# A change to a kernel

A Trainium2 kernel in raw Bass. Each change is traced through the code before it is run; then its result is given, and at the end why.

## The inputs

From the reference program:

~~~python
D_MODEL = 1024
BATCH = 1
SEQ = 512
DEPTH = 1
N_BRANCH = 4
MIX_WIDTH = D_MODEL // N_BRANCH
EPS = 1e-6
Q_BLOCK = 128
A_HEAD_DIM = 64
A_HEADS = MIX_WIDTH // A_HEAD_DIM
IDX_HEADS = 8
IDX_DIM = 32
TOPK_MAX = 256
POOL_WINDOWS = (2, 4, 8, 16)
POOL_GROUPS = len(POOL_WINDOWS)
POOL_GROUP_DIM = MIX_WIDTH // POOL_GROUPS
GMLP_CHUNK = 128
GMLP_GROUPS = 4
GMLP_GROUP_DIM = MIX_WIDTH // GMLP_GROUPS
SB_HEAD_DIM = 64
SB_HEADS = MIX_WIDTH // SB_HEAD_DIM
D_FF = ((8 * D_MODEL + 3 * 256 - 1) // (3 * 256)) * 256
SPLIT_SIZES = (
    MIX_WIDTH, MIX_WIDTH, MIX_WIDTH,
    IDX_HEADS * IDX_DIM,
    IDX_DIM,
    IDX_HEADS,
    MIX_WIDTH,
    MIX_WIDTH, MIX_WIDTH,
    MIX_WIDTH, MIX_WIDTH, MIX_WIDTH,
    N_BRANCH * D_MODEL,
)
D_IN = sum(SPLIT_SIZES)
kernel_name = "hybrid_gated_dsa_pool_gmlp_stickbreak"
_drawn_inputs = setup_inputs
def setup_inputs(seed: int = 0) -> dict:
    key = jax.random.key(seed)
    ks = jax.random.split(key, 17)
    f32 = jnp.float32
    def nrm(k, shape, s):
        return jax.random.normal(k, shape, f32) * s
    return {
        "x": nrm(ks[0], (BATCH, SEQ, D_MODEL), 1.0),
        "mix_norm": 1.0 + nrm(ks[1], (DEPTH, D_MODEL), 0.05),
        "w_in": nrm(ks[2], (DEPTH, D_MODEL, D_IN), D_MODEL ** -0.5),
        "attn_q_norm": 1.0 + nrm(ks[3], (DEPTH, A_HEAD_DIM), 0.05),
        "attn_k_norm": 1.0 + nrm(ks[4], (DEPTH, A_HEAD_DIM), 0.05),
        "pool_w": nrm(ks[5], (DEPTH, POOL_GROUPS, POOL_GROUP_DIM, POOL_GROUP_DIM), POOL_GROUP_DIM ** -0.5),
        "pool_scale": 1.0 + nrm(ks[6], (DEPTH, MIX_WIDTH), 0.05),
        "gmlp_norm": 1.0 + nrm(ks[7], (DEPTH, MIX_WIDTH), 0.05),
        "gmlp_w_s": nrm(ks[8], (DEPTH, GMLP_GROUPS, GMLP_CHUNK, GMLP_CHUNK), GMLP_CHUNK ** -0.5),
        "gmlp_b": 1.0 + nrm(ks[9], (DEPTH, GMLP_GROUPS, GMLP_CHUNK), 0.1),
        "w_branch": nrm(ks[10], (DEPTH, N_BRANCH, MIX_WIDTH, D_MODEL), MIX_WIDTH ** -0.5),
        "w_out": nrm(ks[11], (DEPTH, D_MODEL, D_MODEL), D_MODEL ** -0.5),
        "ffn_norm": 1.0 + nrm(ks[12], (DEPTH, D_MODEL), 0.05),
        "w_ffn_gate": nrm(ks[13], (DEPTH, D_MODEL, D_FF), D_MODEL ** -0.5),
        "w_ffn_up": nrm(ks[14], (DEPTH, D_MODEL, D_FF), D_MODEL ** -0.5),
        "w_ffn_down": nrm(ks[15], (DEPTH, D_FF, D_MODEL), D_FF ** -0.5),
    }
def setup_inputs(seed=0):
    import zlib
    import numpy as np
    out = dict(_drawn_inputs(seed))
    spreads = {}
    factors = {'attn_q_norm': 8.0,
     'attn_k_norm': 8.0,
     'gmlp_norm': 5.109,
     'pool_scale': 3.996,
     'gmlp_b': 2.821,
     'ffn_norm': 3.755}
    for name, (base, spread) in spreads.items():
        noise = np.random.default_rng([zlib.crc32(name.encode()), seed]).standard_normal(out[name].shape)
        drawn = base * np.exp(spread * noise) if base else spread * noise
        out[name] = __import__('jax').numpy.asarray(drawn.astype(out[name].dtype))
    for name, factor in factors.items():
        out[name] = (out[name] * factor).astype(out[name].dtype)
    return out
~~~

## The kernel

This version passes the check below. Parts that the changes do not touch are left out, as marked.

~~~python
import itertools
from contextlib import ExitStack
import concourse.bass as bass
from concourse import mybir
ALU = mybir.AluOpType
ACT = mybir.ActivationFunctionType
AX = mybir.AxisListType
F32 = mybir.dt.float32
F32R = mybir.dt.float32r
BF16 = mybir.dt.bfloat16
P = 128
EPS = 1e-6
# ... lines 13 to 23 left out
def hybrid_layer(nc, x, mix_norm, w_in, attn_q_norm, attn_k_norm, pool_w, pool_scale, gmlp_norm,
                 gmlp_w_s, gmlp_b, w_branch, w_out, ffn_norm, w_ffn_gate, w_ffn_up, w_ffn_down, out):
    _, SEQ, D = x.shape
# ... lines 27 to 29 left out
    KT = D // P
    MT = MIX // P
    CW = 256
    CT = CW // P
    CHUNK = KT * CW
    HALF = D // 2
    KC = CHUNK // HALF
# ... lines 37 to 51 left out
    chunks.append(("toks", in_cols(w_in, col["sv"]), KT, CW, "sv"))
    BRANCHES = (2, 1, 3, 0)
    O_SET = (0, 1, 2, 0)
    for m, n in enumerate(BRANCHES):
# ... lines 56 to 58 left out
        for q in range(D // CW):
            chunks.append(("rows", in_cols(w_in, col["gl"] + n * D + q * CW), KT, CW, ("gate", m, q)))
# ... lines 61 to 74 left out
    PAIRS = [D_FF // CW // 2, (D_FF // CW + 1) // 2]
# ... lines 76 to 78 left out
    for part, pairs in enumerate(PAIRS):
        part_at.append(len(chunks))
        for i in range(pairs):
            for w in (w_ffn_gate, w_ffn_up):
                chunks.append(("ffn", in_cols(w, (part * PAIRS[0] + i) * CW), KT, CW, None))
# ... lines 84 to 86 left out
    QT = KC
    assert PAIRS[0] * CT == 2 * QT + CT and PAIRS[1] * CT == 3 * QT and QT * HALF == CHUNK
    DOWN = len(chunks)
    def down_block(stage, k0, half, n=QT):
        r0 = (stage * FF_PART + k0) * P
        return w_ffn_down[0, r0:r0 + n * P, half * HALF:(half + 1) * HALF].rearrange("(k p) d -> p k d", p=P)
    FIRST_DOWN = down_at[0]
    F11, FLEFT, F21, FT2, FT3, FT1, FT4, F22, FRIGHT = range(FIRST_DOWN, FIRST_DOWN + 9)
    chunks[F11] = ("down", down_block(0, 0, 0), QT, HALF, None)
# ... lines 96 to 98 left out
    DOWN_SRC = {DB11: down_block(1, 0, 0), DB21: down_block(1, QT, 0), DPL: down_block(1, 2 * QT, 0),
                DPR: down_block(1, 2 * QT, 1)}
    for c in range(DOWN, DOWN + 9):
        chunks.append(("down", DOWN_SRC.get(c), QT, HALF, None))
    NC = len(chunks)
    DOWN_UNITS = (((F11, "A11", (6, 7), True), (FLEFT, "plain1", (2, 3), False), (F21, "A12", (2, 3), False),
                   (FT2, "S2", (6, 7), False), (FLEFT, "plain2", (0, 1), False), (FT3, "S3", (4, 5), True),
                   (FT1, "S1", (6, 7), False), (FT4, "A22", (0, 1), False), (F22, "S4", (4, 5), False),
                   (FRIGHT, "plain2", (6, 7), False), (FRIGHT, "plain1", (4, 5), False)),
                  ((DB11, "A11", (6, 7), True), (DB21, "A12", (2, 3), False), (DPL, "plain1", (2, 3), False),
                   (DT2, "S2", (6, 7), False), (DPL, "plain2", (0, 1), False), (DT3, "S3", (4, 5), True),
                   (DT1, "S1", (6, 7), False), (DPR, "plain2", (6, 7), False), (DPR, "plain1", (4, 5), False),
                   (DT4, "A22", (0, 1), False), (DB22, "S4", (4, 5), False)))
    UNITS = len(DOWN_UNITS[0])
    def unit_tile(stage, n, t):
# ... lines 114 to 120 stand in the diff
        return c // 2 + 1 - (4 if c > FIRST_DOWN else 0)
    PLAIN = [MIXER_CHUNKS, MIXER_CHUNKS + 1]
    for c in PLAIN:
        chunks[c] = ("plain",) + chunks[c][1:]
    WINO = [c for c in range(NC) if chunks[c][0] == "ffn"]
    wino_index = {c: m for m, c in enumerate(WINO)}
    fill_at, f = [], 0
    for kind, _, _, cols, _ in chunks:
        fill_at.append(f)
        f += {"rows": cols // P, "toks": 2, "proj": KT, "acc": 0, "plain": CT, "ffn": 0, "down": 0}[kind]
    fill_at.append(f)
    QUAD = KT // 2 * P
    W_COLS = 14 * QUAD
    A11, A12, A22, S3, S2, S1, S4 = range(7)
# ... lines 135 to 138 left out
    def w_at(c):
        if c in PAIR_AT:
            return PAIR_AT[c] * CHUNK
        if c < MIXER_CHUNKS:
            return c % 2 * CHUNK
# ... lines 144 to 149 left out
        at = PLAIN[0] if c in PLAIN else max(d for d in down_at if d <= c)
# ... lines 151 to 159 left out
    with ExitStack() as ctx:
        top = [(nc.sbuf_base + 63) // 64 * 64]
        def place(name, shape, dt=F32, at=None):
            size = 4
            for n in shape[1:]:
                size *= n
            if at is None:
                at = top[0]
                top[0] += (size + 63) // 64 * 64
            return nc.alloc_sbuf_tensor_at(name, shape, dt, offset=at)
        def sem(name):
            return ctx.enter_context(nc.semaphore(name))
        KB = 1024
        VECS = KT + 2 * MT + 2
        NORMS = 2 * TT * HEADS + TT
        X0 = top[0]
        x_sb = place("x_sb", [P, TT, D])
        gv = place("gv", [P, TT, MIX], at=X0)
        gu = place("gu", [P, MT, SEQ], at=X0 + 4 * KB)
        mixed = place("mixed", [P, MT, SEQ], at=X0 + 8 * KB)
        f22 = place("f22", [P, CHUNK], at=X0)
        f21 = place("f21", [P, CHUNK], at=X0 + 8 * KB)
# ... lines 182 to 188 stand in the diff
        top[0] -= (W_COLS - 2 * CHUNK) * 4
        L0 = top[0]
        gates = place("gates", [P, KT, SEQ])
        branch = place("branch", [P, KT, SEQ], at=L0)
# ... lines 193 to 196 left out
        act_junk2 = place("act_junk2", [P, 2, D], at=L0 + 20 * KB)
        qk = place("qk", [P, 2, TT, MIX], at=L0 + 48 * KB)
        iq_hi = place("iq_hi", [P, 2, SEQ], F32R, at=L0 + 32 * KB)
        iq_lo = place("iq_lo", [P, 2, SEQ], F32R, at=L0 + 36 * KB)
        sq_tmp = place("sq_tmp", [P, TT, MIX], at=L0 + 8 * KB)
        PW = PAD + SEQ
        pin = place("pin", [P, MT, PW], at=L0 + 12 * KB)
        s2 = place("s2", [P, MT, PW], at=L0 + 12 * KB + 8 * PW)
        s4 = place("s4", [P, MT, PW], at=L0 + 12 * KB + 16 * PW)
        s8 = place("s8", [P, 1, PW], at=L0 + 12 * KB + 24 * PW)
        s16 = place("s16", [P, 1, PW], at=L0 + 12 * KB + 28 * PW)
        A0 = L0 + (W_COLS - 2 * CHUNK) * 4
        h2 = place("h2", [P, TT, D], at=A0)
        ffn_gain = place("ffn_gain", [P, D], at=A0 + 16 * KB)
        h2T = place("h2T", [P, KT, SEQ // 2], at=A0 + 20 * KB)
# ... lines 212 to 215 left out
        TWO = top[0]
        two = place("two", [P, 2, SEQ])
        assert A0 + 2 * HIDDEN * SEQ * 4 <= top[0]
        w_hi = place("w_hi", [P, W_COLS], F32R)
        top[0] -= (W_COLS - 2 * CHUNK) * 4
        qT = place("qT", [P, MT, SEQ])
        kT = place("kT", [P, MT, SEQ])
        AV = top[0]
# ... lines 224 to 231 left out
        q_lo = place("q_lo", [P, HEADS, SEQ], F32R, at=X0 + 8 * KB)
        stick_sum = place("stick_sum", [P, SEQ], at=TWO)
        T0 = top[0]
# ... lines 235 to 239 left out
        S0 = top[0]
# ... lines 241 to 243 left out
        relu = place("relu", [P, 4, SEQ], at=S0 + 8 * KB)
# ... lines 245 to 254 left out
        top[0] = S0 + 16 * KB
# ... lines 256 to 260 left out
        top[0] = SV0 + TT * HEADS * P * 4 - 4 * (SEQ - P)
# ... lines 262 to 294 left out
        A_BLOCK = {"A11": (slice(0, QT), T1ST), "A21": (slice(0, QT), T2ND), "A12": (slice(QT, 2 * QT), T1ST),
# ... lines 296 to 300 left out
        def block_of(t, name):
            ks, toks = A_BLOCK[name]
# ... lines 303 to 314 left out
                    "S1": (block_of(a_hi, "A12"), two_tiles(a_hi)), "S2": (block_of(a_hi, "A11"), two_tiles(a_lo)),
# ... lines 316 to 322 left out
            return {"S1": two_tiles(a_top), "S2": two_tiles(a_sum), "S3": block_of(a_sum, "A21"),
                    "S4": block_of(a_sum, "A12")}[name]
# ... lines 325 to 360 left out
        S = {n: sem(n) for n in names}
# ... lines 362 to 402 left out
        def _(sp):
            def load_x(t):
                sp.dma_start(x_sb[:, t, :], x[0, t * P:(t + 1) * P, :]).then_inc(x_ready[t], 16)
            def load(c):
                _, src, nk, cols, _ = chunks[c]
# ... lines 408 to 448 left out
            sp.wait_ge(lo_ready, F11)
# ... lines 450 to 566 left out
        def _(act):
# ... lines 568 to 573 left out
            def split(c):
                n = chunks[c][2] * chunks[c][3]
                act.wait_ge(raw_ready[c % 2], 16 * raw_count(c))
                if before_at(c) is not None:
                    wait_used(act, before_at(c))
                nact.activation(w_hi[:, w_at(c):w_at(c) + n], raw[:, c % 2, 0:n], ACT.Copy).then_inc(hi_ready, 1)
# ... lines 580 to 609 left out
            def split_first(second):
                n = chunks[0][2] * chunks[0][3] // 2
                part = slice(n * second, n * (second + 1))
                nact.activation(w_hi[:, part], raw[:, 0, part], ACT.Copy).then_inc(hi_ready if second else S["first_hi"], 1)
            def h_high(half):
                cols = slice(half * SEQ // 2, (half + 1) * SEQ // 2)
# ... lines 616 to 834 left out
            for c in range(MIXER_CHUNKS):
                late = chunks[c][0] == "proj" and chunks[c][4] > 0
                if AK < c + 1 < MIXER_CHUNKS and not split_early(c + 1) and not late:
                    split(c + 1)
# ... lines 839 to 842 left out
                if split_early(c + 2):
                    split(c + 2)
# ... lines 845 to 847 left out
                        stack_high(queries, src, lambda x: slice(x, HEADS, 2), 1.0)
                if chunks[c][4] == ("gate", N_BRANCH - 1, D // CW - 1):
                    merged_high(KT - 1)
                slot(c)
            def h2_high(t):
# ... lines 853 to 859 stand in the diff
                for half in range(2):
                    act.wait_ge(S["h2_lo_ready"], 2 * t + half + 1)
                    ks = slice(half * KT // 2, (half + 1) * KT // 2)
                    nact.activation(h2T[:, ks, t * P:(t + 1) * P],
                                    bank[4 + 2 * (t % 2) + half][:, :].rearrange("p (k t) -> p k t", t=P), ACT.Copy)\
# ... lines 865 to 873 left out
            split(MIXER_CHUNKS)
# ... lines 875 to 890 left out
            split(PLAIN[1])
            def wino_split(c, step):
                m = wino_index[c]
                if step == 0:
                    act.wait_ge(raw_ready[c % 2], 16 * raw_count(c))
                    wait_used(act, before_at(c))
                    nact.activation(quad(w_hi, c, A11, 2), raw[:, c % 2, :].rearrange("p (k c) -> p k c", c=CW)[:, :, 0:P],
                                    ACT.Copy).then_inc(S["quad_hi_ready"], 1)
                elif step == 1:
                    nact.activation(quad(w_hi, c, A22), raw_quad(c, 1, 1), ACT.Copy).then_inc(hi_ready, 1)
                elif step == 2:
                    act.wait_ge(S["sum_made"], 4 * m + 3)
                    nact.activation(quad(w_hi, c, S3, 2), quad(w_sum, c, S3, 2), ACT.Copy)                        .then_inc(S["quad_hi_ready"], 1)
                else:
                    act.wait_ge(S["sum_made"], 4 * m + 4)
                    nact.activation(quad(w_hi, c, S1, 2), quad(w_sum, c, S1, 2), ACT.Copy)                        .then_inc(S["quad_hi_ready"], 1)
            def split_ahead(c, *steps):
# ... lines 908 to 910 left out
                elif c < NC and 0 in steps:
                    split(c)
# ... lines 913 to 916 left out
            def hidden_high(pair, j, taken_so_far):
                n = hidden_tile(pair, j)
                toks = T1ST if n < QT else slice(0, SEQ)
                act.wait_ge(S["up_taken"], taken_so_far)
                nact.activation(a_hi[:, n, toks], a_sum[:, n, toks], ACT.Copy).then_inc(S["a_hi_ready"], 1)
# ... lines 922 to 924 left out
            def block_split(c):
                wait_used(act, before_at(c), c in (F21, DB21))
                nact.activation(w_hi[:, w_at(c):w_at(c) + w_size(c)], weights_of(c), ACT.Copy).then_inc(hi_ready, 1)
            def sum_high(stage, name, made):
                act.wait_ge(S["s_made"], 4 * stage + made)
                nact.activation(a_parts(stage, name)[0], a_whole(stage, name), ACT.Copy).then_inc(S["s_hi_ready"], 1)
            def seed(stage, n, t, to):
                act.wait_ge(S["down_tile"], unit_tile(stage, n, t))
# ... lines 933 to 972 left out
            for c in WINO:
                m = wino_index[c]
                pair, up = pair_of(c)
                f0, f1, first, last = wino_bank[up]
                act.wait_ge(S["product_done"], 7 * m + 1)
                act.wait_ge(S["up_taken" if up else "gate_taken"], CT * pair)
                nact.activation(f0[:, T1ST], first[:, T1ST], ACT.Copy).then_inc(S["c11_seeded"], 1)
# ... lines 980 to 992 left out
                nact.activation(f0[:, T2ND], first[:, T1ST], ACT.Copy).then_inc(S["c12_seeded"], 1)
# ... lines 994 to 1040 left out
        def _(dve):
# ... lines 1042 to 1047 left out
            def split(c):
                n = chunks[c][2] * chunks[c][3]
                dve.wait_ge(hi_ready, c + 1)
                at = slice(w_at(c), w_at(c) + n)
                vec.tensor_tensor(w_lo[:, at], raw[:, c % 2, 0:n], w_hi[:, at].bitcast(F32), ALU.subtract)\
                    .then_inc(lo_ready, 1)
# ... lines 1054 to 1091 left out
            def h_low(half, ks):
                cols = slice(half * SEQ // 2, (half + 1) * SEQ // 2)
                for k in ks:
                    n = half * KT + k
                    dve.wait_ge(S["h_hi_ready"], n + 1)
                    vec.scalar_tensor_tensor(out=h_lo[:, k, cols], in0=bank[3 + n % 5][:, 0:SEQ // 2],
                                             scalar=vcol[:, MIXN + k:MIXN + k + 1], in1=h_hi[:, k, cols].bitcast(F32),
                                             op0=ALU.mult, op1=ALU.subtract).then_inc(S["h_lo_ready"], 1)
            normed(0)
            FIRST = chunks[0][2] * chunks[0][3]
            for at, low in ((slice(0, FIRST // 2), S["first_lo"]), (slice(FIRST // 2, FIRST), lo_ready)):
                dve.wait_ge(hi_ready if low is lo_ready else S["first_hi"], 1)
                vec.tensor_tensor(w_lo[:, at], raw[:, 0, at], w_hi[:, at].bitcast(F32), ALU.subtract).then_inc(low, 1)
# ... lines 1105 to 1179 left out
            def gate_mixed():
# ... lines 1181 to 1190 left out
                for i in range(MT):
                    dve.wait_ge(S["o_hi_ready"], i + 1)
                    vec.tensor_tensor(o_lo[:, O_SET[0], i, :], mixed[:, i, :], o_hi[:, O_SET[0], i, :].bitcast(F32),
                                      ALU.subtract).then_inc(S["o_lo_ready"], 1)
            def pool_means():
# ... lines 1196 to 1200 left out
                for g, (s, i, up) in enumerate(tiles):
                    r = slice(64 * up, 64 * up + 64)
                    last = vec.scalar_tensor_tensor(out=s[r, i, PAD:PW], in0=s[r, i, PAD:PW],
# ... lines 1204 to 1227 left out
            def weights_low(h, parts=range(3)):
                for i in parts:
                    a, z = SB_PARTS[i]
                    dve.wait_ge(S["weight_hi_ready"], 3 * h + i + 1)
                    vec.tensor_tensor(weight_lo[:, a:z], bank[2 + 3 * (h % 2) + i][:, 0:z - a],
                                      weight_hi[:, a:z].bitcast(F32), ALU.subtract).then_inc(S["weight_lo_ready"], 1)
# ... lines 1234 to 1238 left out
            def stick_out(h):
                dve.wait_ge(S["o_hi_ready"], O_DONE[1] + h + 1)
                r, _ = head_rows(h)
                vec.tensor_tensor(o_lo[r, O_SET[2], h // 2, :], stick_sum[r, :],
                                  o_hi[r, O_SET[2], h // 2, :].bitcast(F32), ALU.subtract).then_inc(S["o_lo_ready"], 1)
# ... lines 1244 to 1337 left out
            for c in range(MIXER_CHUNKS):
                kind, _, _, _, what = chunks[c]
                if AK < c + 1 < MIXER_CHUNKS and (kind, what) != ("proj", 0) and not split_early(c + 1):
                    split(c + 1)
                if what == "ik":
                    dve.wait_ge(S["ik_hi_ready"], 1)
                    vec.tensor_tensor(ik_stack[64:96, :], bank[0][0:32, :], ik_stack[0:32, :].bitcast(F32),
                                      ALU.subtract).then_inc(taken[0], 1)
                if what == "iq":
                    for j in range(MT):
                        dve.wait_ge(S["iq_hi_ready"], j + 1)
                        b = (fill_at[c] + j) % 2
                        vec.tensor_tensor(iq_lo[:, j, :], bank[2 if j else b][:, :], iq_hi[:, j, :].bitcast(F32),
                                          ALU.subtract).then_inc(taken[b], 1)
# ... lines 1352 to 1363 left out
                if what == "sv":
                    for j in range(2):
# ... lines 1366 to 1368 left out
                        for x in range(2):
                            hi, lo = head_rows(x)
                            ins = vec.tensor_tensor(sv2[:, 2 * j:2 * j + 2, x::2, lo], by_head[:, :, x::2, :],
                                                    sv2[:, 2 * j:2 * j + 2, x::2, hi].bitcast(F32), ALU.subtract)
                        ins.then_inc(taken[b], 1)
                if split_early(c + 2):
                    split(c + 2)
# ... lines 1376 to 1387 left out
                if isinstance(what, tuple) and what[0] == "gate" and what[1] > 0:
# ... lines 1389 to 1395 left out
                        v = x_sb[:, t, (what[0] % 2) * HALF:(what[0] % 2 + 1) * HALF]
                        vec.tensor_tensor(v, v, acc_bank(a)[:, :], ALU.add).then_inc(S["x1_taken"], 1)
                slot(c)
            def h2_low(t):
# ... lines 1400 to 1408 stand in the diff
            link(vec.tensor_scalar(stat[:, 0:TT], sums[:, 0:TT], 1.0 / D, EPS, ALU.mult, ALU.add))
            dve.wait_ge(S["gain_in"], 16)
            def add_half(t):
                dve.wait_ge(S["acc_filled"], TT + t + 1)
# ... lines 1413 to 1442 left out
            def block_sums():
                b11, b21 = h2T[:, 0:KT // 2, :], h2T[:, KT // 2:KT, :]
                dve.wait_ge(S["h2_copied"], 4)
                dve.wait_ge(S["h2_turned"], 2 * TT)
                for t in (0, 1):
                    last = vec.tensor_tensor(t_sum[:, T1, :, t * P:(t + 1) * P], turned(t, 0), b11[:, :, t * P:(t + 1) * P],
                                             ALU.subtract)
                last.then_inc(S["t_made"], 1)
                dve.wait_ge(S["t_made"], 1)
                for t in (0, 1):
                    last = vec.tensor_tensor(t_sum[:, T2, :, t * P:(t + 1) * P], turned(t, 1),
                                             t_sum[:, T1, :, t * P:(t + 1) * P], ALU.subtract)
                last.then_inc(S["t_made"], 1)
                dve.wait_ge(S["t_made"], 2)
                vec.tensor_tensor(t_sum[:, T3], t_sum[:, T2], b11, ALU.subtract).then_inc(S["t_made"], 1)
                vec.tensor_tensor(t_sum[:, T4], b21, t_sum[:, T2], ALU.subtract).then_inc(S["t_made"], 1)
            def t_low(i):
                dve.wait_ge(S["t_hi_ready"], (T3, T2, T1, T4).index(i) + 1)
                vec.tensor_tensor(t_lo[:, i], t_sum[:, i], t_hi[:, i].bitcast(F32), ALU.subtract)\
                    .then_inc(S["t_lo_ready"], 1)
            def weight_sums(c):
                m = wino_index[c]
                s1, s2_, s3, s4_ = (quad(w_sum, c, s).rearrange("p (k c) -> p k c", c=P)
                                    for s in (S1, S2, S3, S4))
# ... lines 1467 to 1469 left out
                vec.tensor_tensor(s3, raw_quad(c, 0, 0), raw_quad(c, 1, 0), ALU.subtract).then_inc(S["sum_made"], 1)
                dve.wait_ge(S["sum_made"], 4 * m + 1)
                vec.tensor_tensor(s2_, s1, raw_quad(c, 0, 0), ALU.subtract).then_inc(S["sum_made"], 1)
                dve.wait_ge(S["sum_made"], 4 * m + 3)
                vec.tensor_tensor(s4_, raw_quad(c, 0, 1), s2_, ALU.subtract).then_inc(S["sum_made"], 1)
            def weight_lows(c, step):
                m = wino_index[c]
                if step == 0:
                    dve.wait_ge(S["quad_hi_ready"], 3 * m + 1)
                    vec.tensor_tensor(quad(w_lo, c, A11, 2).rearrange("p (k c) -> p k c", c=P),
                                      raw[:, c % 2, :].rearrange("p (k c) -> p k c", c=CW)[:, :, 0:P],
                                      quad(w_hi, c, A11, 2).bitcast(F32).rearrange("p (k c) -> p k c", c=P), ALU.subtract)                        .then_inc(S["quad_lo_ready"], 1)
                elif step == 1:
                    dve.wait_ge(hi_ready, c + 1)
                    vec.tensor_tensor(quad(w_lo, c, A22).rearrange("p (k c) -> p k c", c=P), raw_quad(c, 1, 1),
                                      quad(w_hi, c, A22).bitcast(F32).rearrange("p (k c) -> p k c", c=P), ALU.subtract)                        .then_inc(lo_ready, 1)
                else:
# ... lines 1487 to 1489 left out
                    vec.tensor_tensor(quad(w_lo, c, s, 2), quad(w_sum, c, s, 2),
                                      quad(w_hi, c, s, 2).bitcast(F32), ALU.subtract).then_inc(S["quad_lo_ready"], 1)
# ... lines 1492 to 1504 left out
            def hidden_low(pair, j, ready_so_far):
                n = hidden_tile(pair, j)
                dve.wait_ge(S["a_hi_ready"], ready_so_far)
                vec.tensor_tensor(a_lo[:, n, :], a_sum[:, n, :], a_hi[:, n, :].bitcast(F32), ALU.subtract)\
                    .then_inc(S["a_lo_ready"], 1)
            def left_sum(stage, name, a, b, op, made, products=0):
                if products:
                    dve.wait_ge(S["product_done"], 7 * (len(WINO) - 1) + products)
                if made:
                    dve.wait_ge(S["s_made"], 4 * stage + made)
                vec.tensor_tensor(a_whole(stage, name), a_whole(stage, a), a_whole(stage, b), op).then_inc(S["s_made"], 1)
            def left_low(stage, name):
                hi, lo = a_parts(stage, name)
                vec.tensor_tensor(lo, a_whole(stage, name), hi.bitcast(F32), ALU.subtract)\
                    .then_inc(S["part_lo_ready"], 1)
            def block_low(c):
                dve.wait_ge(hi_ready, c + 1)
                at = slice(w_at(c), w_at(c) + w_size(c))
                vec.tensor_tensor(w_lo[:, at], weights_of(c), w_hi[:, at].bitcast(F32), ALU.subtract).then_inc(lo_ready, 1)
            def block_sum(dst, a, b):
                vec.tensor_tensor(dst, a, b, ALU.subtract).then_inc(S["b_sum_made"], 1)
            def add_tile(stage, n, t, token_tile, half, since=0):
                dve.wait_ge(S["down_tile"], unit_tile(stage, n, t))
                dve.wait_ge(S["x1_taken"], X_BASE[stage] + since)
                v = x_sb[:, token_tile, half * HALF:(half + 1) * HALF]
                vec.tensor_tensor(v, v, bank[DOWN_UNITS[stage][n][2][t]][:, :], ALU.add).then_inc(S["x1_taken"], 1)
            def first_down():
                dve.wait_ge(S["f12_in"], 16)
                dve.wait_ge(lo_ready, F11 + 1)
                b11_, b12_, b21_, b22_ = raw[:, F11 % 2, :], raw[:, (F11 + 1) % 2, :], f21[:, :], f22[:, :]
# ... lines 1535 to 1542 left out
                left_low(0, "S2")
# ... lines 1544 to 1550 left out
                left_low(0, "S3")
                dve.wait_ge(S["s_hi_ready"], 3)
                left_low(0, "S1")
                block_low(FT1)
                block_low(FT4)
                left_low(0, "A22")
# ... lines 1557 to 1565 left out
                left_low(0, "S4")
# ... lines 1567 to 1575 left out
            split(PLAIN[1])
# ... lines 1577 to 1583 left out
            t_low(T1)
            split_ahead(WINO[0], 3)
            t_low(T4)
            for c in WINO:
                m = wino_index[c]
# ... lines 1589 to 1601 stand in the diff
                dve.wait_ge(S["product_done"], 7 * m + 3)
                dve.wait_ge(S["seventh_copied"], m + 1)
                dve.wait_ge(S["up_taken" if up else "gate_taken"], CT * pair)
                vec.tensor_tensor(f1[:, T1ST], first[:, T1ST], seventh[:, up, :], ALU.add).then_inc(S["c21_seeded"], 1)
                if m == 0:
                    for j in range(CT):
                        dve.wait_ge(filled, fill_at[PLAIN[1]] + j + 1)
                        hidden(0, j, bank[(fill_at[PLAIN[1]] + j) % 2])
                    split_ahead(c + 1, 0, 1)
                else:
# ... lines 1612 to 1617 stand in the diff
                dve.wait_ge(S["c12_seeded"], m + 1)
                vec.tensor_tensor(f1[:, T2ND], first[:, T1ST], seventh[:, up, :], ALU.add).then_inc(S["c22_ready"], 1)
                if m == 0:
                    split_ahead(c + 1, 2, 3)
                if c == F11 - 2:
                    dve.wait_ge(S["up_taken"], CT * 2 * QT // CT)
                    left_sum(0, "S1", "A21", "A22", ALU.add, 0)
                    left_sum(0, "S2", "S1", "A11", ALU.subtract, 1)
                    left_sum(0, "S3", "A11", "A21", ALU.subtract, 1)
                if c == DOWN - 1:
                    left_sum(1, "S4", "A12", "S2", ALU.subtract, 2, 5)
                if up:
# ... lines 1630 to 1635 left out
                    if pair == PAIRS[0] + QT // CT:
                        dve.wait_ge(S["a_hi_ready"], CT * pair)
                        left_low(1, "A11")
                    if c == F11 - 1:
                        first_down()
                    elif c < DOWN - 1 and hidden_tile(pair, 0) >= 2 * QT:
# ... lines 1642 to 1644 left out
            left_low(1, "A12")
# ... lines 1646 to 1648 left out
            block_sum(b11[:, :], b12[:, :], b11[:, :])
# ... lines 1650 to 1653 left out
            block_sum(weights_of(DT2), b22[:, :], b11[:, :])
# ... lines 1655 to 1657 left out
            left_low(1, "S2")
            block_low(DT2)
            left_sum(1, "S3", "A11", "A21", ALU.subtract, 3, 6)
            dve.wait_ge(S["b_sum_made"], 4 + 2)
            block_sum(b12[:, :], b22[:, :], b12[:, :])
            dve.wait_ge(S["s_hi_ready"], 4 + 3)
            left_low(1, "S3")
# ... lines 1665 to 1667 left out
            left_low(1, "S1")
            dve.wait_ge(S["b21_in"], 16)
            block_sum(b21[:, :], b21[:, :], weights_of(DT2))
            block_low(DT1)
            left_low(1, "A22")
# ... lines 1673 to 1678 left out
            left_low(1, "S4")
# ... lines 1680 to 1686 left out
            for cols in LAST:
                v = x_sb[:, LAST_TILE, cols]
                vec.tensor_tensor(v, v, bank[DOWN_UNITS[1][10][2][1]][:, cols.start - HALF:cols.stop - HALF], ALU.add)\
                    .then_inc(S["last_taken"], 1)
        @block.tensor
        def _(pe):
            mm = nc.tensor.matmul
            def three(dst, l_hi, l_lo, r_hi, r_lo, start, stop):
                mm(dst, l_hi, r_hi, start=start, stop=False)
                mm(dst, l_hi, r_lo, start=False, stop=False)
                return mm(dst, l_lo, r_hi, start=False, stop=stop)
            def take_bank(f):
# ... lines 1699 to 1710 stand in the diff
                for j in range(2):
                    wait_bank(j)
                    for t in range(2):
                        if j or t:
                            between(2 * j + t)
                        rows = slice((2 * j + t) * P, (2 * j + t + 1) * P)
                        for k in range(KT):
                            w = slice(w_at(c) + k * CW, w_at(c) + (k + 1) * CW)
                            last = three(bank[(f0 + j) % 2][:, t * CW:(t + 1) * CW], h_hi[:, k, rows], h_lo[:, k, rows],
                                         w_hi[:, w], w_lo[:, w], k == 0, k == KT - 1)
                    last.then_inc(filled, 1)
            def one_tile(c, t, dst):
                rows = slice(t * P, (t + 1) * P)
                for k in range(KT):
                    w = slice(w_at(c) + k * CW, w_at(c) + (k + 1) * CW)
                    last = three(dst, h_hi[:, k, rows], h_lo[:, k, rows], w_hi[:, w], w_lo[:, w], k == 0, k == KT - 1)
                return last
            def pair_tile(c, t, dst, halfway=lambda: None):
                rows = slice(t * P, (t + 1) * P)
                for k in range(KT):
                    if k == KT // 2:
                        halfway()
                    last = three(dst, h_hi[:, k, rows], h_lo[:, k, rows], pair_weights(w_hi, c, k), pair_weights(w_lo, c, k),
                                 k == 0, k == KT - 1)
                return last
            def pair_chunk(c, between):
# ... lines 1737 to 1746 left out
                for j in range(2):
                    b = take_bank(f + j)
                    if j == c - AVAL:
                        one_tile(c, 0, b[:, 0:CW])
                        between(1 if c == AVAL else 2)
                        one_tile(c, 1, b[:, CW:2 * CW]).then_inc(filled, 1)
# ... lines 1753 to 1760 left out
            def proj_chunk(c, m):
                pe.wait_ge(S["o_lo_ready"], O_DONE[m])
                for d in range(KT):
                    b = take_bank(fill_at[c] + d)
                    for k in range(MT):
                        w = slice(w_at(c) + k * D + d * P, w_at(c) + k * D + (d + 1) * P)
                        last = three(b[:, :], w_hi[:, w], w_lo[:, w], o_hi[:, O_SET[m], k, :],
                                     o_lo[:, O_SET[m], k, :], k == 0, k == MT - 1)
                    last.then_inc(filled, 1)
            def acc_chunk(c, l_hi, l_lo):
                _, _, nk, _, (group, k0, first, last_) = chunks[c]
# ... lines 1772 to 1805 left out
            def first_chunks():
# ... lines 1807 to 1810 left out
                for half in range(2):
                    cols = slice(half * SEQ // 2, (half + 1) * SEQ // 2)
# ... lines 1813 to 1996 left out
            for c in range(1, MIXER_CHUNKS - 2):
                kind, _, _, cols, what = chunks[c]
# ... lines 1999 to 2003 left out
                if kind == "rows":
                    rows_chunk(c, cols, lambda j: take_bank(fill_at[c] + j))
# ... lines 2006 to 2025 left out
            for pair in range(0, TT, 2):
                for c in range(MIXER_CHUNKS - 2, MIXER_CHUNKS):
# ... lines 2028 to 2030 left out
                    for t in (pair, pair + 1):
# ... lines 2032 to 2034 left out
                        for k in range(KC):
                            w = slice(w_at(c) + k * HALF, w_at(c) + (k + 1) * HALF)
                            last = three(acc_bank(TT + t)[:, :], mg_hi[:, k0 + k, rows], mg_lo[:, k0 + k, rows],
                                         w_hi[:, w], w_lo[:, w], k0 + k == 0, k0 + k == KT - 1)
# ... lines 2039 to 2046 left out
            first = PLAIN[0]
            pe.wait_ge(hi_ready, first + 1)
            pe.wait_ge(lo_ready, first + 1)
            for half in range(2):
                cols = slice(half * SEQ // 2, (half + 1) * SEQ // 2)
                pe.wait_ge(S["h2_lo_ready"], TT * (half + 1) - 1)
                for j in range(CT):
                    b = take_bank(fill_at[first] + j)
                    for k in range(KT):
# ... lines 2056 to 2062 stand in the diff
                        elif (half, j, k) == (0, 1, 2):
                            turn_h2(3)
                    if half == 1:
                        last.then_inc(filled, 1)
            pe.wait_ge(hi_ready, first + 2)
            pe.wait_ge(lo_ready, first + 2)
# ... lines 2069 to 2075 stand in the diff
                m = wino_index[c]
                _, up = pair_of(c)
                f0, f1, one, seven = wino_bank[up]
                def product(dst, s, of_h, begin):
                    for k in range(KT // 2):
                        at = w_at(c) + s * QUAD + k * P
# ... lines 2082 to 2088 stand in the diff
                        ins = mm(dst, l_lo, r_hi, start=False, stop=k == KT // 2 - 1, skip_group_check=True)
                    ins.then_inc(S["product_done"], 1)
                T1, T2, T3, T4 = range(4)
                pe.wait_ge(S["quad_hi_ready"], 3 * m + 1)
                pe.wait_ge(S["quad_lo_ready"], 3 * m + 1)
# ... lines 2094 to 2100 left out
                product(one[:, T1ST], A11, B11, True)
# ... lines 2102 to 2104 left out
                product(seven[:, T1ST], S3, T3, True)
                pe.wait_ge(S["c11_seeded"], m + 1)
                pe.wait_ge(S["t_lo_ready"], 2)
                product(one[:, T1ST], S2, T2, False)
                product(f0[:, T1ST], A12, B21, False)
# ... lines 2110 to 2113 left out
                product(one[:, T1ST], S1, T1, False)
                pe.wait_ge(hi_ready, c + 1)
                pe.wait_ge(lo_ready, c + 1)
                product(f1[:, T1ST], A22, T4, False)
                pe.wait_ge(S["c12_seeded"], m + 1)
                product(f0[:, T2ND], S4, B22, False)
            SEEDED = ({1: 1, 2: 1, 4: 3, 8: 5, 9: 5}, {1: 1, 4: 3, 7: 5, 8: 5})
            def down_stage(stage, products):
                for n, (c, name, banks, anew) in enumerate(DOWN_UNITS[stage]):
# ... lines 2123 to 2130 stand in the diff
                        for s in ("seventh_copied", "c12_seeded", "c22_ready"):
                            pe.wait_ge(S[s], products - (1 if n == 0 else 0))
                    l_hi, l_lo = a_parts(stage, name)
                    for t in range(2):
                        if n in SEEDED[stage]:
                            pe.wait_ge(S["down_seeded"], 6 * stage + SEEDED[stage][n] + t)
                        rows = slice(t * P, (t + 1) * P)
                        for k in range(tiles):
                            if c in (DPL, FLEFT) and k >= tiles - CT:
                                pe.wait_ge(S["a_lo_ready"], CT * stage + k + 1)
                            w = slice(w_at(c) + k * HALF, w_at(c) + (k + 1) * HALF)
                            mm(bank[banks[t]][:, :], l_hi[:, k, rows], w_hi[:, w], start=anew and k == 0, stop=False,
                               skip_group_check=True)
                            mm(bank[banks[t]][:, :], l_hi[:, k, rows], w_lo[:, w], start=False, stop=False,
                               skip_group_check=True)
                            ins = mm(bank[banks[t]][:, :], l_lo[:, k, rows], w_hi[:, w], start=False,
                                     stop=k == tiles - 1, skip_group_check=True)
                        ins.then_inc(S["down_tile"], 1)
            for c in WINO:
                wino_chunk(c)
                if c == F11 - 1:
# ... lines 2152 to 2171 left out
~~~

## The check

Each version is built for the chip and then run in the instruction-level simulator with its race detector on. The run must end, and the outputs must be finite and agree with the reference within bounds. A version can fail by a data race, a semaphore race, a deadlock, NaN or inf, wrong values, a read of memory that it has not written, or a refusal by the build. The simulator fills memory that was never written with NaN and refuses most reads of bytes that still belong to an earlier tile. The race detector takes semaphore waits and drains, with what follows from them, as order. Queue order serves between TensorE's matmuls and transposes, except in the row-tile case below; on another engine it does not order a compute instruction's write after an earlier compute instruction's read, whatever the distance. It also counts as data races, when nothing orders them, two engines on one PSUM bank and 32-partition quadrant, reads included; two matmuls from different row tiles of one tiling mode into one bank and quadrant; and two Pool instructions in which different Q7 cores both read or both write the same 16 partitions, the cores being counted from each operand's start partition. A wait on an engine's compute instruction covers its earlier compute instructions. Most reads of SBUF or PSUM bytes last written under another tensor's name are refused, padding included.

## Change 1, to the kernel above

~~~diff
--- before.py
+++ after.py
@@ -114,7 +114,8 @@
         return 2 * UNITS * stage + 2 * n + t + 1
     LAST_UNIT = {c: max((stage, n) for stage in range(2) for n, u in enumerate(DOWN_UNITS[stage]) if u[0] == c)
                  for first in (FIRST_DOWN, DOWN) for c in range(first, first + 9)}
-    PART_LO = {"A11": 1, "A12": 2, "S2": 3, "S3": 4, "S1": 5, "A22": 6, "S4": 7}
+    PART_LO = tuple({name: n + 1 for n, name in enumerate(order.split())}
+                    for order in ("A12 A11 S2 S3 S1 A22 S4", "A11 A12 S2 S3 S1 A22 S4"))
     X_SUMS = 12
     X_BASE = (2 * TT, 2 * TT + X_SUMS)
     def raw_count(c):
@@ -182,7 +183,10 @@
         H0 = top[0]
         h_hi = place("h_hi", [P, KT, SEQ], F32R)
         h_lo = place("h_lo", [P, KT, SEQ], F32R)
-        b11, b21, b12, b22 = (place(f"b{n}", [P, CHUNK], at=H0 + i * 8 * KB) for i, n in enumerate((11, 21, 12, 22)))
+        f_hi = place("f_hi", [P, KT, SEQ], F32R, at=H0 + 64)
+        f_lo = place("f_lo", [P, KT, SEQ], F32R, at=H0 + 64 + 16 * KB)
+        top[0] += 128
+        b11, b21, b12, b22 = (place(f"b{n}", [P, CHUNK], at=H0 + 64 + i * 8 * KB) for i, n in enumerate((11, 21, 12, 22)))
         raw = place("raw", [P, 2, CHUNK])
         w_lo = place("w_lo", [P, W_COLS], F32R)
         w_sum = place("w_sum", [P, W_COLS], at=top[0] - W_COLS * 4)
@@ -853,7 +857,7 @@
                 for half in range(2):
                     act.wait_ge(S["h2_turned"], 2 * t + half + 1)
                     ks = slice(half * KT // 2, (half + 1) * KT // 2)
-                    nact.activation(h_hi[:, ks, t * P:(t + 1) * P],
+                    nact.activation(f_hi[:, ks, t * P:(t + 1) * P],
                                     bank[4 + 2 * (t % 2) + half][:, :].rearrange("p (k t) -> p k t", t=P), ACT.Copy)\
                         .then_inc(S["h2_hi_ready"], 1)
             def h2_copy(t):
@@ -1400,9 +1404,9 @@
                 for half in range(2):
                     dve.wait_ge(S["h2_hi_ready"], 2 * t + half + 1)
                     ks = slice(half * KT // 2, (half + 1) * KT // 2)
-                    vec.tensor_tensor(h_lo[:, ks, t * P:(t + 1) * P],
+                    vec.tensor_tensor(f_lo[:, ks, t * P:(t + 1) * P],
                                       bank[4 + 2 * (t % 2) + half][:, :].rearrange("p (k t) -> p k t", t=P),
-                                      h_hi[:, ks, t * P:(t + 1) * P].bitcast(F32), ALU.subtract)\
+                                      f_hi[:, ks, t * P:(t + 1) * P].bitcast(F32), ALU.subtract)\
                         .then_inc(S["h2_lo_ready"], 1)
             split(MIXER_CHUNKS)
             dve.wait_ge(S["squares_summed"], 4 + TT)
@@ -1589,13 +1593,12 @@
                 pair, up = pair_of(c)
                 f0, f1, first, _ = wino_bank[up]
                 sums_ahead(c + 1)
+                if c == F11 - 2:
+                    dve.wait_ge(S["a_hi_ready"], CT * 2 * QT // CT)
+                    left_low(0, "A12")
                 if c == F11 - 1:
                     dve.wait_ge(S["s_made"], 3)
-                    dve.wait_ge(S["a_hi_ready"], CT * 2 * QT // CT)
                     left_low(0, "A11")
-                    left_low(0, "A12")
-                    dve.wait_ge(S["part_lo_ready"], 2)
-                    left_sum(0, "S4", "A12", "S2", ALU.subtract, 2)
                 if c == DOWN - 1:
                     dve.wait_ge(S["up_taken"], CT * (PAIRS[0] + 2 * QT // CT))
                     left_sum(1, "S1", "A21", "A22", ALU.add, 0, 2)
@@ -1612,6 +1615,8 @@
                     split_ahead(c + 1, 0, 1, 2, 3)
                 if c == F11 - 1:
                     block_low(FLEFT)
+                    dve.wait_ge(S["part_lo_ready"], 1)
+                    left_sum(0, "S4", "A12", "S2", ALU.subtract, 3)
                 if c == DOWN - 1:
                     left_sum(1, "S2", "S1", "A11", ALU.subtract, 1, 3)
                 dve.wait_ge(S["product_done"], 7 * m + 6)
@@ -1699,12 +1704,12 @@
                 if f >= 2:
                     pe.wait_ge(taken[f % 2], f // 2)
                 return bank[f % 2]
-            def rows_chunk(c, cols, bank_of):
+            def rows_chunk(c, cols, bank_of, right_hi=h_hi, right_lo=h_lo):
                 for j in range(cols // P):
                     b = bank_of(j)
                     for k in range(KT):
                         w = slice(w_at(c) + k * cols + j * P, w_at(c) + k * cols + (j + 1) * P)
-                        last = three(b[:, :], w_hi[:, w], w_lo[:, w], h_hi[:, k, :], h_lo[:, k, :],
+                        last = three(b[:, :], w_hi[:, w], w_lo[:, w], right_hi[:, k, :], right_lo[:, k, :],
                                      k == 0, k == KT - 1)
                     last.then_inc(filled, 1)
             def toks_chunk(c, f0, wait_bank, between):
@@ -2056,7 +2061,7 @@
                         if j == 0 and k == KT // 2:
                             pe.wait_ge(S["h2_lo_ready"], TT * (half + 1))
                         w = slice(w_at(first) + k * CW + j * P, w_at(first) + k * CW + (j + 1) * P)
-                        last = three(b[:, cols], w_hi[:, w], w_lo[:, w], h_hi[:, k, cols], h_lo[:, k, cols],
+                        last = three(b[:, cols], w_hi[:, w], w_lo[:, w], f_hi[:, k, cols], f_lo[:, k, cols],
                                      k == 0, k == KT - 1)
                         if (half, j, k) == (0, 1, 0):
                             turn_h2(2)
@@ -2069,7 +2074,7 @@
             def up_bank(j):
                 pe.wait_ge(S["gate_taken"], j + 1)
                 return bank[(fill_at[first + 1] + j) % 2]
-            rows_chunk(first + 1, CW, up_bank)
+            rows_chunk(first + 1, CW, up_bank, f_hi, f_lo)
             LOWER, UPPER = slice(0, KT // 2), slice(KT // 2, KT)
             B11, B21, B22 = (LOWER, T1ST), (UPPER, T1ST), (UPPER, T2ND)
             def wino_chunk(c):
@@ -2082,7 +2087,7 @@
                         if isinstance(of_h, int):
                             r_hi, r_lo = t_hi[:, of_h, k, :], t_lo[:, of_h, k, :]
                         else:
-                            r_hi, r_lo = (h[:, of_h[0].start + k, of_h[1]] for h in (h_hi, h_lo))
+                            r_hi, r_lo = (h[:, of_h[0].start + k, of_h[1]] for h in (f_hi, f_lo))
                         l_hi, l_lo = w_hi[:, at:at + P], w_lo[:, at:at + P]
                         mm(dst, l_hi, r_hi, start=begin and k == 0, stop=False, skip_group_check=True)
                         mm(dst, l_hi, r_lo, start=False, stop=False, skip_group_check=True)
@@ -2123,8 +2128,8 @@
                     tiles = chunks[c][2]
                     pe.wait_ge(hi_ready, c + 1)
                     pe.wait_ge(lo_ready, c + 1)
-                    if name in PART_LO:
-                        pe.wait_ge(S["part_lo_ready"], len(PART_LO) * stage + PART_LO[name])
+                    if name in PART_LO[stage]:
+                        pe.wait_ge(S["part_lo_ready"], len(PART_LO[0]) * stage + PART_LO[stage][name])
                     else:
                         pe.wait_ge(S["a_lo_ready"], CT * stage + (tiles - CT if stage else 1))
                     if anew:
~~~

### Trace

**Step 1. The hunks.**
- `PART_LO` becomes a tuple of two dictionaries, with A12 before A11 in stage 0. It indexes waits on `part_lo_ready`.
- New F32R tensors `f_hi` and `f_lo` stand at H0+64 and H0+64+16 KB. `top[0]` grows by 128. `b11..b22` move up 64 bytes.
- The ACT `h2_high` writes `f_hi`. The DVE `h2_low` writes `f_lo` and reads `f_hi`.
- DVE: `left_low(0, "A12")` with its `a_hi_ready` wait moves to the top of c == F11-2. At F11-1 only A11 stays at the top, and the S4 sum goes below `block_low(FLEFT)`, waiting `part_lo_ready` 1 and `s_made` 3.
- PE: `rows_chunk` takes the right operand as arguments. The first plain chunk, the second plain chunk and `product` read `f_hi`/`f_lo`.
- `down_stage` indexes `PART_LO[stage]`.

**Step 2. Addresses.** KT = 8 and SEQ = 512, so each of `h_hi` and `h_lo` is 8 × 512 × 4 = 16384 bytes. `h_hi` is H0..H0+16384 and `h_lo` ends at H0+32768. `f_hi` is H0+64..H0+16448, and `f_lo` is H0+16448..H0+32832. With `top[0] += 128`, `raw` starts at H0+32896, so `f_lo` ends 64 bytes below it. CHUNK = 8 × 256 = 2048 words = 8 KB, so the four b tensors cover H0+64..H0+32832, exactly the f pair. No overlap with `raw` arises. Growth is 128 bytes and the total cannot be formed from the printed lines.

**Step 3. Does a write of `f_hi` meet a late reader of `h_hi` or `h_lo`?** The skew makes `f_hi`'s last 64 bytes lie on the first 64 of `h_lo`, so ACT now writes bytes that DVE once wrote and PE read. `h2_high` begins with `act.wait_ge(S["h2_turned"], 2 * t + half + 1)`. The name `turn_h2` and its calls inside the PE loops place that increment on PE. The mixer matmuls reading `h_hi`/`h_lo` stand earlier in PE order, and a wait on an engine's compute instruction covers its earlier compute instructions. PE itself waited for DVE's writes to `h_lo`, so those are ordered too. `f_lo` is written after `h2_hi_ready`, which inherits the same order. This closes on the `h2_turned` wait.

**Step 4. Is every moved read written under the new name?** For t = 0..3 and half = 0, 1, `h2_high` writes `f_hi[:, ks, t*128:(t+1)*128]` with ks 0..3 then 4..7. Eight writes fill the whole tensor. `h2_low` fills `f_lo` the same way.

The first plain chunk waits `h2_lo_ready` 3 for half 0, k 0..3, then 4 at k = 4. The count 3 covers (t0,h0), (t0,h1) and (t1,h0); k 0..3 needs only half 0 of t = 0 and 1. For half 1 the counts are 7 and 8, the same pattern. The second plain chunk passes `f_hi, f_lo`. `product` takes `(h_hi, h_lo)` replaced by `(f_hi, f_lo)` with `of_h[0].start + k` at 0..3 or 4..7.

`block_sums` reads `h2T` and the banks, not the h pair. All printed FFN readers are renamed. The default arguments are evaluated when `rows_chunk` is defined, long after placement. F32R is kept, and DVE reads `f_hi` through `bitcast(F32)`.

**Step 5. Do the b tensors over f create a hazard?** Their loads and their waits are in left-out lines. Their bytes coincide with the f pair as they formerly did with the h pair, and `block_sum` writes `b11`, `b12` and `b21` after the last FFN chunk. The skew opens no new byte pair within the FFN phase.

**Step 6. Counts of `part_lo_ready`.** Stage 0 DVE order: A12 at F11-2 (1), A11 at F11-1 (2), then in `first_down` S2 (3), S3 (4), S1 (5), A22 (6), S4 (7). The dictionary for stage 0 says A12 1, A11 2, S2 3 onward. PE's unit 0 (A11) waits 2, unit 2 (A12) waits 1, both right. Stage 1: A11 8, A12 9, S2 10; `len(PART_LO[0])` is 7, so 7+1 and 7+2 match. All increments come from DVE in one order, so no other increment can meet a wait.

**Step 7. Can the earlier `a_hi_ready` wait hang?** D_FF = 11 × 256 = 2816, PAIRS = [5, 6], QT = 4. The wait is 2 × 8 // 2 = 8 tiles, pairs 0..3. c = F11-2 is the gate chunk of pair 4 and F11-3 the up chunk of pair 3, after which DVE has produced tiles 6 and 7. ACT's `hidden_high` needs `up_taken` up to 8, already given.

The question is whether ACT converts tiles 6 and 7 only after something DVE does later in F11-2, such as `c21_seeded`. The call site is left out. The printed code does show `hidden_low` run under `if up:` (branch `elif c < DOWN - 1 and hidden_tile(pair, 0) >= 2 * QT`), with its `a_hi_ready` argument not shown.

On ACT's side, entering F11-2 it needs `product_done` 7m+1. PE gives that from splits made in the previous iteration. `sums_ahead(c + 1)` precedes the new wait, so ACT's `sum_made` waits for c+1 are not withheld by it. No printed dependency closes a cycle; the exact place remains unseen.

**Step 8. Operands of the early A12.** A12 is tiles 4..7, `T1ST`. `hidden_high` converts `slice(0, SEQ)` there since n ≥ QT, so all four tiles of `a_hi` and, through `up_taken`, of `a_sum` are complete at 8. The three sums made at the end of F11-2 write S1 to `a_top`, S2 to `two_tiles(a_sum)` and S3 to the A21 block. None is named an A12 input.

Dropping the `s_made` 3 wait before A12 could matter if A12's low half shares bytes with something S1, S2 or S3 reads or writes. `a_parts` for A12 is left out. In stage 1, `left_sum(1, "S1", "A21", "A22", …)` is issued at the top of DOWN-1 and A12's low after the loop, so that order gives no answer. No printed overlap is found.

**Step 9. S4 in place.** `a_whole` gives S4 as `block_of(a_sum, "A12")`, so the sum overwrites bytes that `left_low(0, "A12")` read. Queue order would not cover a write after a read on DVE. `dve.wait_ge(S["part_lo_ready"], 1)` now names exactly A12's increment, and that closes it. ACT's reads of those `a_sum` tiles are covered by the `a_hi_ready` 8 wait one iteration earlier. `made` = 3 ensures that S2 is complete (S1 = 1, S2 = 2, S3 = 3).

S4 raises `s_made` to 4 before `first_down`, whose `left_low(0, "S4")` comes last, so the delay starves nothing printed. PE reads neither `a_sum` block.

**Step 10. A11 without its own `a_hi_ready`.** The same engine met count 8 at F11-2 and the semaphore only rises, so tiles 0..3 of `a_hi` are covered. `s_made` 3 is kept.

**Step 11. Weighing.** No printed line yields a race, a wrong count or a stale name. The remaining risks are the unseen place of ACT's `hidden_high` (hang) and unseen aliases of A12's low half. The riskiest new access is the in-place S4 write, closed by the wait on `part_lo_ready` 1; the skewed `f_hi` write is closed by `h2_turned`. The forecast is that the version passes.

Verdict before the run: it passes the check (chance of passing: 80 in 100).

### Result

The version passed the check. It also gave the right result on a Trainium2 chip.

## Why change 1 passed

A near version failed with a data race:

~~~text
RaceCondition: Single-core race (core 0)
READ(f_hi_57) without proper synchronization with prior op WRITE(b12_61) that updates b12_in to 16, but this READ only waited on b12_in >= 0. The prior op is SDMA packets on HWDGE queue of SP (qSPDynamicHW) engines 0,1,2,3,4,5,6,7,8,9,10,11,12,13,14,15 (#84 on engine 0).
Prior Instruction I-306 :  SP DMACopy out=[dt.float32@b12_61_set:[[2048, 128], [512, 4], [1, 512]]] in=[dt.float32@in_w_ffn_down_dram_set+1311232:[[1024, 128], [131072, 4], [1, 512]]] queue=qSPDynamicHW mode=Copy oob_is_err=True cce_op=AluOpType.bypass single_packet=False ant_dge_precooked=True  update:S[b12_in]+=16
[cut]
~~~

From that version to this one (the hunks that bear on the fault; 4 others are left out):

~~~diff
--- before.py
+++ after.py
@@ -186,5 +187,5 @@
         f_lo = place("f_lo", [P, KT, SEQ], F32R, at=H0 + 64 + 16 * KB)
         top[0] += 128
-        b11, b21, b12, b22 = (place(f"b{n}", [P, CHUNK], at=H0 + i * 8 * KB) for i, n in enumerate((11, 21, 12, 22)))
+        b11, b21, b12, b22 = (place(f"b{n}", [P, CHUNK], at=H0 + 64 + i * 8 * KB) for i, n in enumerate((11, 21, 12, 22)))
         raw = place("raw", [P, 2, CHUNK])
         w_lo = place("w_lo", [P, W_COLS], F32R)
~~~

The weakest place is the 64-byte skew under the down-projection weights. `f_hi` fills H0+64 to H0+16448 and `f_lo` ends at H0+32832. With `at=H0 + 64 + i * 8 * KB`, `b11` and `b21` cover the k 0..3 and k 4..7 halves of `f_hi`, and `b12` and `b22` the same halves of `f_lo`. A load into `b12` therefore touches only `f_lo`'s lower half, which in the Winograd products serves only B11, the first product of a chunk.

The near version kept `at=H0 + i * 8 * KB`. Its `b12` began at H0+16384, on the last 64 bytes of `f_hi`: k = 7, tokens 496 to 511. These belong to B22, which the last product, `product(f0[:, T2ND], S4, B22, False)`, still reads. The message names that pair of tensors, READ(f_hi_57) against WRITE(b12_61), with the read waiting only on `b12_in >= 0`. That the read is this product is likely; the printed part does not name the instruction, and the load's wait is left out.

The message supplies the rule: a read and a DMA write of the same bytes need an order. The four other hunks between the two versions are left out as not bearing on the fault. The in-place S4 sum is held by `dve.wait_ge(S["part_lo_ready"], 1)`.

The trace in hindsight. The forecast was right. Steps 2 and 5 decided it, by finding that the b tensors cover exactly the f pair; they did not carry this to which half each b tensor takes, and step 11 ranked the S4 write as riskier.

Step 7 is false in "The printed code does show `hidden_low` run under `if up:`": only its definition is printed, and the branch body is left out.

Step 3 rested on the unseen body of `turn_h2`, step 5 on unseen load waits, step 7 on unseen call sites and `hidden_tile`, and step 8 on the unseen `a_parts`. The simulator pass settles the hang doubt of step 7 and the alias doubt of step 8 for that run; the correct chip result is a separate observation.

To carry over. When a buffer that shares bytes with early-loaded tensors is shifted, recompute which part of it each of those tensors covers, and check that part's last reader against the load.
